# A change to a kernel

A Trainium2 kernel in raw Bass. Each change is traced through the code before it is run; then its result is given, and at the end why.

## The inputs

From the reference program:

~~~python
D_MODEL = 1024
BATCH = 1
SEQ = 512
DEPTH = 1
MIX_WIDTH = D_MODEL
ATTN_WIDTH = D_MODEL // 2
GDN_WIDTH = MIX_WIDTH - ATTN_WIDTH
DIFF_HEAD_DIM = 128
DIFF_QK_DIM = DIFF_HEAD_DIM // 2
DIFF_HEADS = ATTN_WIDTH // DIFF_HEAD_DIM
ATTN_BLOCK = 128
GDN_HEAD_DIM = 128
GDN_HEADS = GDN_WIDTH // GDN_HEAD_DIM
CONV_WIDTH = 4
GDN_CHUNK = 64
IN_COLS = 3 * ATTN_WIDTH + 4 * GDN_WIDTH + 2 * GDN_HEADS
N_KEYS = 128
N_EXPERTS = N_KEYS * N_KEYS
PEER_HEADS = 8
PEER_TOPK = 16
PEER_KEY_DIM = 256
PEER_HALF = PEER_KEY_DIM // 2
PEER_BLOCK = 128
MOD_CHUNKS = 6
NORM_EPS = 1e-6
NEG_INF = -1e30
kernel_name = "hymba_diffattn_gdn_peer_layer"
_drawn_inputs = setup_inputs
def setup_inputs(seed: int = 0) -> dict:
    key = jax.random.key(seed)
    ks = jax.random.split(key, 24)
    D = D_MODEL
    def nrm(k, shape, scale):
        return jax.random.normal(k, shape, jnp.float32) * scale
    dt = jnp.exp(jax.random.uniform(ks[10], (DEPTH, GDN_HEADS), jnp.float32,
                                    minval=math.log(1e-3), maxval=math.log(1e-1)))
    return {
        "x": nrm(ks[0], (BATCH, SEQ, D), 1.0),
        "c": nrm(ks[1], (BATCH, D), 1.0),
        "w_mod": nrm(ks[2], (DEPTH, D, MOD_CHUNKS * D), 0.5 * D ** -0.5),
        "b_mod": nrm(ks[3], (DEPTH, MOD_CHUNKS * D), 0.01),
        "pre_mix_gain": 1.0 + nrm(ks[4], (DEPTH, D), 0.02),
        "post_mix_gain": 1.0 + nrm(ks[5], (DEPTH, D), 0.02),
        "pre_ffn_gain": 1.0 + nrm(ks[6], (DEPTH, D), 0.02),
        "post_ffn_gain": 1.0 + nrm(ks[7], (DEPTH, D), 0.02),
        "w_in": nrm(ks[8], (DEPTH, D, IN_COLS), D ** -0.5),
        "conv_w": nrm(ks[9], (DEPTH, CONV_WIDTH, 3 * GDN_WIDTH), CONV_WIDTH ** -0.5),
        "a_log": jnp.log(jax.random.uniform(ks[11], (DEPTH, GDN_HEADS), jnp.float32,
                                             minval=1.0, maxval=16.0)),
        "dt_bias": dt + jnp.log(-jnp.expm1(-dt)),
        "lambda_q1": nrm(ks[12], (DEPTH, DIFF_QK_DIM), 0.1),
        "lambda_k1": nrm(ks[13], (DEPTH, DIFF_QK_DIM), 0.1),
        "lambda_q2": nrm(ks[14], (DEPTH, DIFF_QK_DIM), 0.1),
        "lambda_k2": nrm(ks[15], (DEPTH, DIFF_QK_DIM), 0.1),
        "attn_norm_gain": 1.0 + nrm(ks[16], (DEPTH, DIFF_HEAD_DIM), 0.02),
        "gdn_norm_gain": 1.0 + nrm(ks[17], (DEPTH, GDN_HEAD_DIM), 0.02),
        "w_out": nrm(ks[18], (DEPTH, MIX_WIDTH, D), MIX_WIDTH ** -0.5),
        "w_query": nrm(ks[19], (DEPTH, D, PEER_HEADS * PEER_KEY_DIM), D ** -0.5),
        "sub_keys": nrm(ks[20], (DEPTH, PEER_HEADS, 2, N_KEYS, PEER_HALF), PEER_HALF ** -0.5),
        "expert_down": nrm(ks[21], (DEPTH, N_EXPERTS, D), D ** -0.5),
        "expert_up": nrm(ks[22], (DEPTH, N_EXPERTS, D), D ** -0.5),
    }
def setup_inputs(seed=0):
    import zlib
    import numpy as np
    out = dict(_drawn_inputs(seed))
    spreads = {}
    factors = {'post_ffn_gain': 8.0, 'lambda_q2': 4.591, 'gdn_norm_gain': 3.018}
    for name, (base, spread) in spreads.items():
        noise = np.random.default_rng([zlib.crc32(name.encode()), seed]).standard_normal(out[name].shape)
        drawn = base * np.exp(spread * noise) if base else spread * noise
        out[name] = __import__('jax').numpy.asarray(drawn.astype(out[name].dtype))
    for name, factor in factors.items():
        out[name] = (out[name] * factor).astype(out[name].dtype)
    return out
~~~

## The kernel

This version passes the check below. Parts that the changes do not touch are left out, as marked.

~~~python
import math
from contextlib import ExitStack
import concourse.bass as bass
from concourse import mybir
F32 = mybir.dt.float32
F32R = mybir.dt.float32r
BF16 = mybir.dt.bfloat16
I32 = mybir.dt.int32
U32 = mybir.dt.uint32
ALU = mybir.AluOpType
ACT = mybir.ActivationFunctionType
AX_X = mybir.AxisListType.X
P = 128
D = 1024
SEQ = 512
KD = D // P
NB = SEQ // P
H = 4
HD = 128
QK = 64
CH = 128
NCH = SEQ // CH
CJ = 64
EPS = 1e-6
NEG = -1e30
LOWEST = -3.4e38
LAMBDA_INIT = 0.8 - 0.6 * math.exp(0.0)
PH = 8
TOPK = 16
N_TILES = 128
T_VA, T_Z, T_KQ, T_GDN, T_OUT, T_QUERY = 0, 4, 8, 16, 28, 36
SLOT0 = T_KQ + 2
N_MOD = 48
T_DOWN = 52
T_UP = T_DOWN + N_TILES
T_ALL = T_UP + N_TILES
RAW = 4
SPLIT = 2
AHEAD = RAW + 2
WSLOT = 4
BEST = [9 + 24 * b for b in range(NB)]
NG = NB - 1
TD = NG * P
ROWS = 8
PICKS = PH * TOPK
APICK = 8
MGROUP = 32
DOWN_BANK = (6, 7, 4, 5)
GATE_TILE = 116
# ... lines 50 to 55 stand in the diff
def mod_order(m):
    half, r = divmod(m, 24)
    return (3 * half + r % 2, r // 2) if r < 16 else (3 * half + 2, r - 16)
def build(nc, x, c, mod_tiles, mod_bias_col, gain_cols, in_tiles,
          ba_w, conv_col, a_log, dt_bias, lambdas, head_gain_cols, out_tiles, query_tiles, keys_t,
          expert_tiles, out):
    act_dram = nc.dram_tensor("act_scratch", (N_TILES, P, SEQ), F32).ap()
    gate_flat = nc.dram_tensor("gate_scratch", (CELLS + NG * P * PICKS,), F32).ap()
    gate_dram = gate_flat[0:CELLS].rearrange("(n p t) -> n p t", n=N_TILES, p=P)
    x1_dram = nc.dram_tensor("x1_scratch", (NB, P, D), F32).ap()
    with ExitStack() as ctx:
        def sem(name):
            return ctx.enter_context(nc.semaphore(name))
        cursor = [17408]
        def at(name, shape, dt, offset=None):
            size = 2 if dt == BF16 else 4
            for n in shape[1:]:
                size *= n
            offset = cursor[0] if offset is None else offset
            cursor[0] = offset + (size + 31) // 32 * 32
            assert cursor[0] <= 229344, (name, cursor[0])
            return nc.alloc_sbuf_tensor_at(name, shape, dt, offset=offset)
        ident = at("ident", [P, P], F32)
        acol = at("acol", [P, 2, KD], F32)
        bcol = at("bcol", [P, 2, KD], F32)
        gaincol = at("gaincol", [P, 4, KD], F32)
        modbcol = at("modbcol", [P, 6, KD], F32)
        small = at("small", [P, 64], F32)
        iota16 = at("iota16", [P, TOPK], BF16)
        iotaN = at("iotaN", [P, P], F32)
        gate_m_at = cursor[0]
        gate_m = at("gate_m", [P, D], F32)
        gate_f = at("gate_f", [P, D], F32)
        raw = at("raw", [P, RAW, D], F32)
        whi = at("whi", [P, SPLIT, D], F32R)
        wlo = at("wlo", [P, SPLIT, D], F32R)
        acts = cursor[0]
        act_hi = at("act_hi", [P, KD, SEQ], F32R)
        act_lo = at("act_lo", [P, KD, SEQ], F32R)
        phase = cursor[0]
        xn = at("xn", [P, NB, D], F32)
        kbeg = at("kbeg", [P, NB, 512], F32, phase)
        kdec = at("kdec", [P, NB, 512], F32)
        modx = at("modx", [P, 4, D], F32, phase)
        l2r = at("l2r", [P, 8, SEQ], F32, phase)
        modr = at("modr", [P, 8, D], F32)
        cursor[0] -= 4 * D * 4
        onat = at("onat", [P, NB, D], F32, cursor[0] - 4 * D * 4)
        xs2 = at("xs2", [P, NB, D], F32, cursor[0] - 4 * D * 4)
        kq = cursor[0]
        kaT = at("kaT", [P, H, SEQ], F32)
        qaT = at("qaT", [P, H, SEQ], F32)
        osq = at("osq", [P, NB * D], F32, kq)
        va_at = cursor[0]
        va = at("va", [P, NB, 512], F32)
        zs = at("zs", [P, NB, 512], F32)
        k_at = cursor[0] + 4 * SEQ * 4
        qkvT = at("qkvT", [P, 12, SEQ], F32)
        u = at("u", [P, NB, 512], F32, cursor[0] - 4 * SEQ * 4)
        t_base = cursor[0]
        Tm = at("Tm", [P, NB, 512], F32)
        TT = at("TT", [P, NB, 512], F32)
        PM = at("PM", [P, NB, 512], F32)
        after_t = cursor[0]
        bias = at("bias", [P, 2, 512], F32, t_base)
        pr = at("pr", [P, 2, 2, 512], F32)
        pT = at("pT", [P, 2, 512], F32)
        rel = at("rel", [P, 512], F32)
        negm = at("negm", [P, 512], F32)
        wk = at("wk", [P, 4, 512], F32, t_base + 2 * 512 * 4)
        vbeta = at("vbeta", [P, NB, 512], F32, after_t)
        c_row = at("c_row", [P, D], F32, after_t + D * 4)
        masks = at("masks", [P, 10, P], F32)
        state = at("state", [P, 512], F32)
        vnew = at("vnew", [P, 512], F32)
        ones = at("ones", [P, P], F32, cursor[0] - 512 * 4)
        mrow = at("mrow", [P, 576], F32, cursor[0] + 3 * P * 4)
        gsm = at("gsm", [P, 288], F32)
        baw = at("baw", [P, KD, 8], F32)
        modcol = at("modcol", [P, 6, KD], F32)
# ... lines 136 to 193 left out
        aout = at("aout", [P, 2, SEQ], F32)
# ... lines 195 to 334 left out
        s_act = sem("gelu_done")
        s_ast = [sem(f"act_stored{i}") for i in range(2)]
# ... lines 337 to 370 left out
        def _(sp):
            dq = sp.dma_start
            dq(c_row[:], c.partition_broadcast(P)).then_inc(s_crow, 16)
            for b in range(NB):
                dq(xn[:, b, :], x[b]).then_inc(s_x, 16)
            for dst, src in [(gaincol[:], gain_cols), (modbcol[:], mod_bias_col), (baw[:], ba_w)]:
                dq(dst, src).then_inc(s_c, 16)
            def load_mod(m):
                if m == 16:
                    sp.wait_ge(s_xT, KD)
                if 8 <= m < 16:
                    sp.wait_ge(s_modu, m - 7)
                if 20 <= m < 24:
                    sp.wait_ge(s_modu, m - 3)
                if m == 24:
                    sp.wait_ge(s_av, H * NB)
                if 26 <= m < 40:
                    sp.wait_ge(s_uw, NB)
                if 32 <= m < 40:
                    sp.wait_ge(s_modu, m - 7)
                dst, landed, _ = mod_slot(m)
                dq(dst, mod_tiles[m]).then_inc(landed, 16)
            def load_raw(n, src):
                if n >= RAW:
                    sp.wait_ge(s_lo, n - RAW + 1)
                dq(raw[:, n % RAW, :], src).then_inc(s_raw[n % RAW], 16)
            for m in range(16):
                load_mod(m)
                if m % 4 == 3:
                    for n in (m // 2 - 1, m // 2):
                        load_raw(n, in_tiles[4 * (n % 2) + n // 2])
            for dst, src in [(mrow[:, 0:48], conv_col),
                             (hgain, head_gain_cols),
                             (alog4, a_log.partition_broadcast(P)),
                             (dt4, dt_bias.partition_broadcast(P)),
                             (lam_in, lambdas.partition_broadcast(P))]:
                dq(dst, src).then_inc(s_hc, 16)
            for n in range(T_KQ, T_OUT):
                for m in range(2 * n, min(2 * n + 2, 24)):
                    load_mod(m)
                load_raw(n, in_tiles[n])
            for n in range(4):
                load_raw(T_OUT + n, out_tiles[n])
            gate_cells = gate_flat[0:CELLS].rearrange("(p q) -> p q", p=P)
            sp.wait_ge(s_zm, 1)
            for q in range(TD * P // (NB * SEQ)):
                dq(gate_cells[:, q * NB * SEQ:(q + 1) * NB * SEQ], zeros[:]).then_inc(s_zst, 16)
            for m in range(24, 32):
                load_mod(m)
            for n in range(4, 8):
                load_raw(T_OUT + n, out_tiles[n])
                for m in range(2 * n + 24, 2 * n + 26):
                    load_mod(m)
            sp.wait_ge(s_on, NB)
            for b in range(NB):
                dq(xn[:, b, :], x[b]).then_inc(s_xr, 16)
            for n in range(4):
                load_raw(T_QUERY + n, query_tiles[n])
            for b in range(NB):
                sp.wait_ge(s_x1[b], 1)
                dq(x1_dram[b], xn[:, b, :]).then_inc(s_x1o, 16)
            sp.wait_ge(s_hlo, 2 * KD)
            sp.wait_ge(s_x1o, 16 * NB)
            dq(keys[:], keys_t).then_inc(s_key, 16)
            for n in range(4, 16):
                load_raw(T_QUERY + n, query_tiles[n])
            for n in range(AHEAD):
                load_raw(T_DOWN + n, expert_tiles[n])
            def down_tiles(t0, count):
                with sp.Fori(0, count // 4) as i:
                    for j in range(4):
                        t = i * 4 + (t0 + j)
                        sp.wait_ge(s_act, t + 1)
                        dq(act_dram[t], aout[:, j % 2, :]).then_inc(s_ast[j % 2], 16)
                        sp.wait_ge(s_lo, t + (T_DOWN + AHEAD - RAW + 1))
                        slot = (T_DOWN + AHEAD + j) % RAW
                        dq(raw[:, slot, :], expert_tiles[t + AHEAD]).then_inc(s_raw[slot], 16)
            def gates_in(t, j):
                dq(a_in[:, j, :], act_dram[t, :, 0:TD]).then_inc(s_ain[j], 16)
                dq(g_in[:, j, :], gate_dram[t]).then_inc(s_gin[j], 16)
            down_tiles(0, 8)
            for m in range(40, N_MOD):
# ... lines 453 to 467 stand in the diff
                    sp.wait_ge(s_lo, t + (T_UP + AHEAD - RAW + 1))
                    dq(raw[:, slot, :], expert_tiles[t + (N_TILES + AHEAD)]).then_inc(s_raw[slot], 16)
                if gates_more:
                    sp.wait_ge(s_cf, t + RAW)
                    gates_in(t + 2 * RAW - 1, (j + RAW - 1) % RAW)
            for r in range(RAW - 1):
                sp.wait_ge(s_cf, r + 1)
                gates_in(r + RAW, r)
            with sp.Fori(0, N_TILES // 4 - 2) as i:
                for j in range(4):
                    up_tile(i * 4 + j, j, True, True)
            for b in range(NB):
                dq(x1[:, b, :], x1_dram[b]).then_inc(s_x1l, 16)
            for t in range(N_TILES - 8, N_TILES):
                up_tile(t, t % 4, t + AHEAD < N_TILES, t + 2 * RAW - 1 < N_TILES)
            for b in FINISH:
                for half in range(2):
                    if b == FINISH[-1] or half == 0:
                        sp.wait_ge(s_yo[b], half + 1)
                    if b == FINISH[-1]:
                        w = slice(half * 512, (half + 1) * 512)
                        dq(out[b][:, w], yo[:, b, w]).then_inc(s_out, 16)
                    elif half == 0:
                        dq(out[b], yo[:, b, :]).then_inc(s_out, 16)
            sp.wait_ge(s_out, 16 * (NB + 1))
        @block.gpsimd
        def _(pool):
            g = nc.gpsimd
            g.memset(ident[:], 0.0)
            g.memset(ones[:], 1.0)
            g.memset(small[:, 0:1], EPS)
            g.iota(xij[:, 0, :], pattern=[[0, P]], base=0, channel_multiplier=1)
            g.iota(xij[:, 1, :], pattern=[[1, P]], base=0, channel_multiplier=0)
            g.iota(rel[:], pattern=[[-1, 512]], base=384, channel_multiplier=1,
                   allow_small_or_imprecise_dtypes=True)
            g.iota(iota16[:], pattern=[[1, TOPK]], base=0, channel_multiplier=0,
                   allow_small_or_imprecise_dtypes=True)
            g.iota(iotaN[:], pattern=[[1, P]], base=0, channel_multiplier=0,
                   allow_small_or_imprecise_dtypes=True)
            g.iota(tokcol, pattern=[[P, NB]], base=0, channel_multiplier=1,
                   allow_small_or_imprecise_dtypes=True)
            g.drain()
            g.affine_select(out=ident[:], in_=ident[:], compare_op=ALU.not_equal, fill=1.0, base=0,
                            pattern=[[-1, P]], channel_multiplier=1).then_inc(s_pool, 1)
            def lo(n, j):
                pool.wait_ge(s_hi, n + 1)
                g.tensor_tensor(wlo[:, j % SPLIT, :], raw[:, j % RAW, :],
                                whi[:, j % SPLIT, :].bitcast(F32), ALU.subtract).then_inc(s_lo, 1)
            def lows(t0, t1):
                with pool.Fori(0, (t1 - t0) // RAW) as i:
                    for j in range(RAW):
                        lo(i * RAW + (t0 + j), t0 + j)
            def by_head(ap):
                return ap.rearrange("p (h n) -> p h n", h=H)
            pool.wait_ge(s_lo, T_KQ)
            lows(T_KQ, T_OUT)
            pool.wait_ge(s_sc, H * NB)
            g.memset(zeros[:], 0.0).then_inc(s_zm, 1)
            pool.wait_ge(s_kg, 2 * NB)
            for t in range(NB):
                q = qkvT[:, 0:H, t * P:(t + 1) * P]
                last = g.tensor_tensor(q, q, by_head(egT[:, t, :]), ALU.mult)
            last.then_inc(s_qg, 1)
            pool.wait_ge(s_uw, NB)
            for c in range(NCH - 1):
                pool.wait_ge(s_st, c + 1)
                g.tensor_tensor(by_head(carried), by_head(state[:]),
                                g_last[:, 4 * c:4 * c + 4].unsqueeze(2).to_broadcast([P, H, P]),
                                ALU.mult).then_inc(s_car, 1)
                if c == 1:
                    pool.wait_ge(s_ams, 2)
                for b in {1: (0,), 2: (1, 2, 3)}.get(c, ()):
                    o = by_head(onat[:, b, 0:512])
                    g.tensor_tensor(o, o, o_ms[:, 8 * b:8 * b + 4].unsqueeze(2).to_broadcast([P, H, P]),
                                    ALU.mult).then_inc(s_ona, 1)
            lows(T_OUT, T_QUERY)
            pool.wait_ge(s_xr, 16 * NB)
            for b in (0, 2):
                pool.wait_ge(s_yg, b // 2 + 1)
                g.tensor_tensor(xn[:, b, :], xn[:, b, :], xs2[:, b, :], ALU.add).then_inc(s_x1[b], 1)
            lows(T_QUERY, T_DOWN)
            for n in range(T_DOWN, T_DOWN + 2):
                pool.wait_ge(s_hi, n + 1)
                g.tensor_tensor(wlo4[:, n % WSLOT, :], raw[:, n % RAW, :],
                                whi4[:, n % WSLOT, :].bitcast(F32), ALU.subtract).then_inc(s_lo, 1)
            act_cells = act_dram.rearrange("n p s -> (n p s)").unsqueeze(1)
            expert_rows = expert_tiles.rearrange("n p d -> (n p) d")
            gate_cells = gate_flat.unsqueeze(1)
            pool.wait_ge(s_zst, 16 * TD * P // (NB * SEQ))
            for b in range(NG):
                for k in range(PICKS):
                    if k % MGROUP == 0:
                        pool.wait_ge(s_mrg, (b * PICKS + k) // MGROUP + 1)
# ... lines 561 to 566 stand in the diff
                        in_=merged[:, b, k:k + 1], in_offset=None).then_inc(s_sct[q % 2], 16)
            def gather_acts(q):
                if q >= 2:
                    pool.wait_ge(s_csp, q - 1)
                for k in range(q * APICK, (q + 1) * APICK):
                    g.indirect_dma_start(
                        out=asp[:, k:k + 1], out_offset=None, in_=act_cells,
                        in_offset=bass.IndirectOffsetOnAxis(ap=idx_act[:, k:k + 1], axis=0)
                    ).then_inc(s_asp[q % 2], 16)
            def gather_rows(q):
                for k in range(q * APICK, (q + 1) * APICK):
                    if k >= ROWS:
                        pool.wait_ge(s_axpy, k - ROWS + 1)
                    g.indirect_dma_start(
                        out=rows[:, k % ROWS, :], out_offset=None, in_=expert_rows,
                        in_offset=bass.IndirectOffsetOnAxis(ap=idx_row[:, k:k + 1], axis=0)
                    ).then_inc(s_rowl[k % ROWS // 2], 16)
            pool.wait_ge(s_idx, 1)
            gather_rows(0)
            for r in range(2):
                pool.wait_ge(s_ast[r], 16 * (N_TILES // 2))
            gather_acts(0)
            for q in range(1, PICKS // APICK):
                gather_acts(q)
                gather_rows(q)
        @block.scalar
        def _(act):
            sc = nc.scalar
            def hi(n):
                raw_wait(act, n)
                if n >= T_DOWN:
                    sc.copy(whi4[:, n % WSLOT, :], raw[:, n % RAW, :]).then_inc(s_hi, 1)
                    return
                if n >= SPLIT:
                    act.wait_ge(s_used, n - SPLIT + 1)
                sc.copy(whi[:, n % SPLIT, :], raw[:, n % RAW, :]).then_inc(s_hi, 1)
            act.wait_ge(s_crow, 16)
            sc.activation(gate_f[:], c_row[:], ACT.Silu).then_inc(s_cc, 1)
            act.wait_ge(s_pool, 1)
            sc.activation(rx[:, 0:1], eps_t, ACT.Sqrt)
            act.wait_ge(s_x, 16 * NB)
            for b in range(2):
                sc.activation(qkvT[:, 0:2, :], xn[:, b, :].rearrange("p (a n) -> p a n", a=2),
                              ACT.Square, accum_out=ssq[:, b:b + 1]).then_inc(s_ssq, 1)
                act.wait_ge(s_ssq, b + 1)
            act.wait_ge(s_xsd, 2)
            sc.activation(rstd, ssq, ACT.Sqrt, scale=1.0 / D, bias=eps_t).then_inc(s_rt, 1)
            act.wait_ge(s_rst, 1)
            for b in range(2):
                last = sc.mul(xn[:, b, :], xn[:, b, :], rstd[:, b:b + 1])
            last.then_inc(s_xs, 1)
            def x_copied(k):
                act.wait_ge(s_xT, k + 1)
                sc.copy(qkvT[:, k, :], bank[k][:]).then_inc(s_xcp, 1)
            def h_made(k):
                act.wait_ge(s_cols, k // 2 + 1)
                if k >= 4:
                    act.wait_ge(s_hlo, k - 3)
                if k < 2:
                    act.wait_ge(s_xT, k + 1)
                else:
                    act.wait_ge(s_xcp, k - 1)
                sc.activation(wk[:, k % 4, :], bank[k][:] if k < 2 else qkvT[:, k, :], ACT.Identity,
                              bias=bcol[:, 0, k:k + 1], scale=acol[:, 0, k:k + 1]).then_inc(s_hf, 1)
                act.wait_ge(s_hf, k + 1)
                sc.copy(act_hi[:, k, :], wk[:, k % 4, :]).then_inc(s_hhi, 1)
            hi(0)
            x_copied(2)
            x_copied(3)
            act.wait_ge(s_c, 16 * 3)
            act.wait_ge(s_xij, 1)
            h_made(0)
            h_made(1)
            hi(1)
            for k in range(4, KD):
                x_copied(k)
            sc.copy(baw_hi[:], baw[:]).then_inc(s_bas, 1)
            hi(2)
            h_made(2)
            h_made(3)
# ... lines 647 to 816 left out
            def y_square(b, half):
                return sc.activation(osq[:, (2 * b + half) * 512:(2 * b + half + 1) * 512],
                                     bank[4 * half + b][:], ACT.Square,
                                     accum_out=ssq2[:, 2 * b + half:2 * b + half + 1])
            for n in range(T_OUT + 4, T_OUT + 6):
                hi(n)
            for b in range(NB):
                y_square(b, 0)
            for n in range(T_OUT + 6, T_QUERY):
                hi(n)
            for b in range(NB + 1):
                if b < NB:
                    if b < NB - 1:
                        act.wait_ge(s_yb, b + 1)
                    else:
                        act.wait_ge(s_used, T_QUERY)
                    y_square(b, 1).then_inc(s_yq, 1)
                if b >= 1:
                    act.wait_ge(s_ym, b)
                    sc.activation(rstd[:, b - 1:b], rstd[:, b - 1:b], ACT.Sqrt).then_inc(s_yr, 1)
            def x1_square(b):
                act.wait_ge(s_x1[b], 1)
                sc.activation(osq[:, b * D:(b + 1) * D], xn[:, b, :], ACT.Square,
                              accum_out=ssq[:, b:b + 1]).then_inc(s_ssq, 1)
            def x1_sqrt(pair):
                act.wait_ge(s_msq, 1 + pair)
                r = rx[:, 2 * pair:2 * pair + 2]
                sc.activation(r, r, ACT.Sqrt).then_inc(s_rt, 1)
            def x1_scale(b):
                act.wait_ge(s_rx, b // 2 + 1)
                sc.mul(xs2[:, b, :], xn[:, b, :], rx[:, b:b + 1]).then_inc(s_xs, 1)
            x1_square(0)
            x1_square(1)
            hi(T_QUERY)
            x1_square(2)
            x1_sqrt(0)
            x1_square(3)
            x1_sqrt(1)
            x1_scale(2)
            hi(T_QUERY + 1)
            shifted(1, hfl2)
            for n in range(16):
                act.wait_ge(s_used, T_QUERY + n + 1)
                if n >= 2:
                    act.wait_ge(s_qs, n - 1)
                sc.copy(qTs[:, n % 2, :], bank[n % 4][:]).then_inc(s_qT, 1)
                hi(T_QUERY + n + 2)
            def hi_of_down(i, j, t0):
                n = T_DOWN + 3 + t0 + j
                act.wait_ge(s_raw[n % RAW], i * 16 + 16 * (n // RAW + 1))
                sc.copy(whi4[:, n % WSLOT, :], raw[:, n % RAW, :]).then_inc(s_hi, 1)
            def gelu_of(i, j, t0, guarded=True):
                act.wait_ge(s_used, i * 4 + (T_DOWN + t0 + j + 1))
                if guarded:
                    act.wait_ge(s_ast[j % 2], i * 32 + 16 * ((t0 + j) // 2))
                sc.activation(aout[:, j % 2, :], bank[DOWN_BANK[j]][:], ACT.Gelu).then_inc(s_act, 1)
            def down_tiles(t0, count):
                with act.Fori(0, count // 4) as i:
                    for j in range(4):
                        hi_of_down(i, j, t0)
                        gelu_of(i, j, t0)
            def picked_exp(b):
                act.wait_ge(s_best, b + 1)
                sc.activation(pick[:, 2, :], best[:].rearrange("p h k -> p (h k)"),
                              ACT.Exp).then_inc(s_gexp, 1)
            hi(T_DOWN + 2)
            for j in range(4):
                hi_of_down(0, j, 0)
                gelu_of(0, j, 0, j >= 2)
            at_tile = 4
            for b in range(NB):
                down_tiles(at_tile, BEST[b] - 1 - at_tile)
                at_tile = BEST[b] - 1
                picked_exp(b)
            down_tiles(at_tile, GATE_TILE - at_tile)
            gate_copy(1)
            down_tiles(GATE_TILE, N_TILES - 4 - GATE_TILE)
            def round_coef(t, j):
                act.wait_ge(s_cf, t + 1)
                sc.copy(chi[:, j % WSLOT, :], coef[:, j % WSLOT, :]).then_inc(s_chi, 1)
# ... lines 897 to 904 stand in the diff
                    round_coef(t + 3, j + 3)
                    n = T_UP + 3 + j
                    act.wait_ge(s_raw[n % RAW], i * 16 + 16 * (n // RAW + 1))
                    sc.copy(whi4[:, n % WSLOT, :], raw[:, n % RAW, :]).then_inc(s_hi, 1)
            with act.Fori(0, N_TILES // 4 - 1) as i:
                for j in range(4):
                    up_ahead(i * 4 + j, i, j, True)
            up_ahead(N_TILES - 4, N_TILES // 4 - 1, 0, True)
            def out_square(b, half):
                w = slice(half * 512, (half + 1) * 512)
                return sc.activation(yo[:, b, w], ysp[:, w] if b == NG else bank[2 * b + half][:],
                                     ACT.Square, accum_out=ssq2[:, 2 * b + half:2 * b + half + 1])
            for n, b in enumerate(FINISH):
                for half in range(2):
                    if b < NG:
                        act.wait_ge(s_yb, NB - 1 + 2 * b + half + 1)
                    elif half == 0:
                        act.wait_ge(s_axpy, PICKS)
                    last = out_square(b, half)
                last.then_inc(s_yq, 1)
                act.wait_ge(s_ym, NB + n + 1)
                sc.activation(rstd[:, b:b + 1], rstd[:, b:b + 1], ACT.Sqrt).then_inc(s_yr, 1)
        @block.tensor
        def _(pe):
            mm = nc.tensor.matmul
            def split_wait(n):
                pe.wait_ge(s_lo, n + 1)
            def column_tile(slot, out_bank, h_low=None, whi=whi, wlo=wlo):
                for k in range(KD):
                    if h_low is not None:
                        pe.wait_ge(s_hlo, h_low + k + 1)
                    w = slice(k * P, (k + 1) * P)
                    mm(out_bank[:], whi[:, slot, w], act_hi[:, k, :], start=(k == 0), stop=False)
                    mm(out_bank[:], whi[:, slot, w], act_lo[:, k, :], start=False, stop=False)
                    last = mm(out_bank[:], wlo[:, slot, w], act_hi[:, k, :], start=False,
                              stop=(k == KD - 1))
                last.then_inc(s_used, 1)
            def natural_tile(slot, q, banks, block_done=None):
                for b in range(NB):
                    for kk in range(2):
                        k = 2 * q + kk
                        w = slice(kk * 512, (kk + 1) * 512)
                        a = slice(b * P, (b + 1) * P)
                        mm(banks[b][:], act_hi[:, k, a], whi[:, slot, w], start=(k == 0), stop=False)
                        mm(banks[b][:], act_hi[:, k, a], wlo[:, slot, w], start=False, stop=False)
                        last = mm(banks[b][:], act_lo[:, k, a], whi[:, slot, w], start=False,
                                  stop=(k == KD - 1))
                    if block_done is not None and b < NB - 1:
                        last.then_inc(block_done, 1)
                last.then_inc(s_used, 1)
            pe.wait_ge(s_pool, 1)
            pe.wait_ge(s_ssq, 1)
            for _ in range(WARM):
                mm(bank[0][:, 0:P], ident[:], ident[:], start=True, stop=True)
            pe.wait_ge(s_xs, 1)
            pe.wait_ge(s_xsd, 3)
            for k in range(KD):
                for b in range(NB):
                    last = nc.tensor.transpose(bank[k][:, b * P:(b + 1) * P],
                                               xn[:, b, k * P:(k + 1) * P], ident[:])
                last.then_inc(s_xT, 1)
            for n in range(T_KQ):
                split_wait(n)
                pe.wait_ge(s_hlo, n // 2 * 2 + 2)
                if n < 2:
                    pe.wait_ge(s_xcp, (2, 6)[n])
                natural_tile(n % SPLIT, n // 2, bank[4:8] if n % 2 else bank[0:4])
            pe.wait_ge(s_nat, NB)
            pe.wait_ge(s_bas, 2)
            for k in range(KD):
                mm(bank[2][0:8, :], baw_hi[:, k, :], act_hi[:, k, :], start=(k == 0), stop=False)
                mm(bank[2][0:8, :], baw_hi[:, k, :], act_lo[:, k, :], start=False, stop=False)
                last = mm(bank[2][0:8, :], baw_lo[:, k, :], act_hi[:, k, :], start=False,
                          stop=(k == KD - 1))
            last.then_inc(s_baT, 1)
            for n in range(T_KQ, SLOT0):
                split_wait(n)
                column_tile(n % SPLIT, bank[n % 2])
            pe.wait_ge(s_bac, 1)
            for b in range(NB):
# ... lines 985 to 1267 left out
            def down_tile(i, j, free):
                t = i * 4 + j
                pe.wait_ge(s_lo, t + (T_DOWN + 1))
                if free:
                    pe.wait_ge(s_act, t - 3)
# ... lines 1273 to 1282 left out
            with pe.Fori(GATE_TILE // 4 - 1, N_TILES // 4) as i:
# ... lines 1284 to 1296 left out
            def up_tile(t, j, start):
                pe.wait_ge(s_lo, t + (T_UP + 1))
                pe.wait_ge(s_clo, t + 1)
                for b in range(NG):
                    if start and b == 2:
                        pe.wait_ge(s_act, N_TILES)
# ... lines 1303 to 1307 left out
            with pe.Fori(1, N_TILES // 4 - 1) as i:
                for j in range(4):
                    up_tile(i * 4 + j, j, False)
            for t in range(N_TILES - 4, N_TILES - LAST):
                up_tile(t, t % 4, False)
            for b in range(NG):
                for half in range(2):
                    for t in range(N_TILES - LAST, N_TILES):
# ... lines 1316 to 1318 left out
                        last = up_half(t, b, half, False, t == N_TILES - 1)
                    last.then_inc(s_yb, 1)
        @block.vector
        def _(dve):
# ... lines 1323 to 1702 left out
            split = [T_DOWN + 2]
# ... lines 1704 to 1743 left out
            def sparse_picks():
                ts(idx_row[:], esp[:], float(N_TILES * P), None, ALU.add)
                ts(idx_act[:], esp[:], float(SEQ), tokcol[:, NG:NB], ALU.mult, ALU.add)
                v.tensor_copy(gsp[:], pick[:, 2, :]).then_inc(s_idx, 1)
            def merge(b):
                for k in range(0, PICKS, 8):
# ... lines 1750 to 1754 left out
                stt(out=spare[:], in0=spare[:], scalar=float(CELLS + b * P * (PICKS - 1)), in1=cell[:],
# ... lines 1756 to 1763 left out
                for k in range(PICKS):
# ... lines 1765 to 1772 left out
            def retrieve(b):
# ... lines 1774 to 1788 left out
                assert split[0] == T_DOWN + BEST[b] + 1, (b, split[0] - T_DOWN)
# ... lines 1790 to 1828 left out
            dve.wait_ge(s_lo, T_DOWN + 2)
# ... lines 1830 to 1865 left out
            for t in range(N_TILES - 3):
                clo_of(t + 3)
                while added < min(PICKS, (t - 4) * 11 // 10):
# ... lines 1869 to 1871 left out
                if t + 5 < N_TILES:
                    coef_of(t + 5)
            while added < PICKS:
# ... lines 1875 to 1896 left out
def kernel(**inputs):
# ... lines 1898 to 1915 left out
    down = a["expert_down"][0].reshape(N_TILES, P, KD, P).transpose(0, 3, 2, 1).reshape(N_TILES, P, D)
    up = a["expert_up"][0].reshape(N_TILES, P, D)
    arrays = {
# ... lines 1919 to 1936 left out
        "expert_tiles": np.concatenate([down, up]),
# ... lines 1938 to 1948 left out
~~~

## The check

Each version is built for the chip and then run in the instruction-level simulator with its race detector on. The run must end, and the outputs must be finite and agree with the reference within bounds. A version can fail by a data race, a semaphore race, a deadlock, NaN or inf, wrong values, a read of memory that it has not written, or a refusal by the build. The simulator fills memory that was never written with NaN and refuses most reads of bytes that still belong to an earlier tile.

## Change 1, to the kernel above

~~~diff
--- before.py
+++ after.py
@@ -50,6 +50,8 @@
 GATE_BANK = (6, 0)
 CELLS = N_TILES * P * TD
 SGROUP = 8
+PER_TILE = 3
+FIRST_PACED = 14
 LAST = 2
 WARM = 10
 FINISH = (3, 0, 1, 2)
@@ -453,15 +455,17 @@
                 load_mod(m)
             down_tiles(8, N_TILES - 12)
             sp.wait_ge(s_idx, 1)
+            for t in range(N_TILES - 4, N_TILES):
+                sp.wait_ge(s_act, t + 1)
+                dq(act_dram[t], aout[:, t % 2, :]).then_inc(s_ast[t % 2], 16)
             for r in range(2):
                 sp.wait_ge(s_sct[r], 8 * PICKS * NG)
             for r in range(2):
-                sp.wait_ge(s_ast[r], 16 * 4)
+                sp.wait_ge(s_ast[r], 16 * (N_TILES // 2))
             for r in range(RAW):
                 gates_in(r, r)
-            down_tiles(N_TILES - 4, 4)
-            for r in range(2):
-                sp.wait_ge(s_ast[r], 16 * (N_TILES // 2))
+            for n in range(N_TILES - 4 + AHEAD, N_TILES + AHEAD):
+                load_raw(T_DOWN + n, expert_tiles[n])
             def up_tile(t, j, raw_more, gates_more):
                 slot = (T_UP + AHEAD + j) % RAW
                 if raw_more:
@@ -561,6 +565,9 @@
                     q = (b * PICKS + k) // SGROUP
                     if k % SGROUP == 0 and q >= 2:
                         pool.wait_ge(s_sct[q % 2], 16 * SGROUP * (q // 2))
+                    pace = FIRST_PACED + (b * PICKS + k) // PER_TILE
+                    if (b * PICKS + k) % PER_TILE == 0 and pace <= N_TILES - 3:
+                        pool.wait_ge(s_act, pace)
                     g.indirect_dma_start(
                         out=gate_cells,
                         out_offset=bass.IndirectOffsetOnAxis(ap=idx_cell[:, b, k:k + 1], axis=0),
@@ -897,8 +904,8 @@
             for j in range(4):
                 hi_of_down(0, j, N_TILES - 4)
                 gelu_of(0, j, N_TILES - 4)
-                if j >= 1:
-                    round_coef(j - 1, j - 1)
+            for j in range(3):
+                round_coef(j, j)
             def up_ahead(t, i, j, more):
                 if more:
                     act.wait_ge(s_used, t + T_UP)
~~~

### Trace

1. Hunks in order.
   - Constants: `PER_TILE = 3` and `FIRST_PACED = 14` are added.
   - SP, after `down_tiles(8, N_TILES - 12)` and the `s_idx` wait: four stores `act_dram[t]` from `aout` for t = 124..127, each behind `s_act >= t+1`. They now stand before the `s_sct` waits. The `s_ast` wait rises from 64 to 1024. `down_tiles(N_TILES - 4, 4)` is removed, and four `load_raw(T_DOWN + n, ...)` for n = 130..133 stand after the `gates_in` calls.
   - Pool: every third scatter waits on `s_act >= 14 + index // 3` while that value is at most 125.
   - ACT: `round_coef(0..2)` moves from inside the loop over the last four down tiles to after it. It touches `s_cf`, `coef`, `chi` and `s_chi`.

2. Numbers: T_DOWN = 52, N_TILES = 128, T_UP = 180, AHEAD = 6, RAW = 4. One removed `down_tiles` trip did four things: wait `s_act >= t+1`, store, wait `s_lo >= t+55`, and load `expert_tiles[t+6]` into raw slot (58 + j) % 4. The two halves were interleaved tile by tile. They are now separated, with all stores first and all loads later.

3. What has been loaded when SP reaches the new store loop? `down_tiles(0, 8)` covers t = 0..7. `down_tiles(8, 116)` covers t = 8..123, and its last trip has t = 120..123. The last load there is `expert_tiles[129]`, global raw number n = 52 + 129 = 181, slot 181 % 4 = 1. Weights of down tiles 124..127 are n = 176..179, so all are already loaded. PE therefore has the raw data for its last tiles.

4. Does ACT need anything further ahead? In its last group, ACT runs for j in 0..3: `hi_of_down(0, j, N_TILES - 4)`, then `gelu_of(0, j, N_TILES - 4)`. The first has `n = T_DOWN + 3 + t0 + j` = 52 + 3 + 124 + j = 179 + j.
   - j = 0: n = 179, slot 3, wait `s_raw[3] >= 16*(44+1)` = 720. Loads with n % 4 = 3 up to 179 are 45, so 720 is reached.
   - j = 1: n = 180, slot 0, wait 16*46 = 736. Loads 0, 4, .., 180 are 46, giving 736.
   - j = 2: n = 181, slot 1, wait 736. Loads 1, .., 181 are 46, giving 736.
   - j = 3: n = 182, slot 2, wait 736. Loads 2, .., 178 are 45, giving 720. The 46th is n = 182, not issued by step 3.

5. Who issues n = 182? `load_raw(T_DOWN + n, expert_tiles[n])` with n = 130 does, the first of the new load loop. SP runs its stream in order. Before that line stand the four store waits, the last being `sp.wait_ge(s_act, t + 1)` at t = 127, thus `s_act >= 128`. After it come `s_sct`, `s_ast >= 1024` and `gates_in`.

6. Who brings `s_act` to 128? `gelu_of` is the only printed increment of it, one per tile. Tile 127 is `gelu_of(0, 3, 124)`, on ACT directly after `hi_of_down(0, 3, 124)`. ACT must therefore pass `s_raw[2] >= 736` first. The gelu group up to tile 126 gives 127 only.

7. Could a different increment of `s_raw[2]` release ACT? The printed increments are `load_raw`, `down_tiles` and `up_tile` on SP. The `up_tile` load `dq(raw[:, slot, :], expert_tiles[t + (N_TILES + AHEAD)])` comes later still. Pool's printed stream has no raw DMA. Count check with the earlier version: at t = 124 SP waited only for `s_act >= 125` and `s_lo >= 179`, then loaded n = 182 well before tile 127's gelu. That confirms that its 46th increment came from this same SP load, so nothing else supplies it.
   The cycle: ACT waits for raw load 182. SP waits for `s_act >= 128` before issuing it. `s_act` 128 comes from ACT's next instruction. This holds on every schedule and does not depend on timing.

8. Can SP get past its earlier waits, so that the hang is really at this place? `s_idx` comes from `sparse_picks` on DVE, whose body is printed though its call is not. SP waited on it at the same place before. The down tiles up to 123 proceed as before on SP. Stores 124 and 125 free `aout` slots 0 and 1 for tiles 126 and 127, since `gelu_of` guards `s_ast[j % 2]` at 16*(124+j)//2-type values: j = 2 wants 16*63 = 1008 on `s_ast[0]`, which stores 0, 2, .., 124 (63 of them) give. Tile 126 can finish and be stored; tile 127 cannot.

9. Does Pool pacing stop earlier? Index 0 waits `s_act >= 14`; index 192 waits 14 + 64 = 78; index 333 waits 14 + 111 = 125, and later ones have pace 126 or more and do not wait. Merging of block b is tied to `retrieve(b)` with BEST = 9, 33, 57, 81, so the merges come from DVE. The tile stream depends on Pool only for `s_lo` up to `T_DOWN + 2`, printed before the scatters; the later `s_lo` increments are not on Pool. Pacing only waits for gelus up to 125, which the stream reaches. No new cycle there from printed lines. `s_act` is monotone by single ACT increments, so `wait_ge` on it is well ordered.

10. The moved `round_coef`: `round_coef(0)` wants `s_cf >= 1`, and coefficients need `gates_in`, which needs `s_sct` on SP. Moving it after tile 127 was needed because SP now waits for `s_act` 128 before `gates_in`. The old place would also have blocked. The move removes that cycle but leaves the one through `hi_of_down` at j = 3.

11. Data hazards of the new order: `aout[:, t % 2, :]` with t = 124..127 equals the gelu's j % 2, and `s_ast` totals are 64 stores of 16 per slot = 1024, matching the new wait. The new `load_raw` waits `s_lo >= n - 3`, i.e. 182 - 3 = 179, the same as before. These are consistent, but the loads are never reached.

12. Weighing: the only certain fault is the wait cycle between SP (`s_act >= 128`) and ACT (`s_raw[2] >= 736` for n = 182). It needs no unseen line: ACT's look-ahead of three tiles reaches raw load 130 relative to T_DOWN, one beyond what `down_tiles` to tile 123 supplies. No printed new access races before it. The forecast is a deadlock near the end of the down phase.

Verdict before the run: it deadlocks (chance of passing: 3 in 100).

### Result

The version deadlocked.

~~~text
DeadlockException: Deadlock detected!
simulate(): machine quiescent with 6 timeline(s) still parked — deadlock:
  Core 0: ACT waits for SP, SP waits for ACT.
  The program has branches, so an instruction said to be still to come may never run.
  Core 0: ACT is stuck at I-4162 (TensorCopy, kernel.py:874): raw_landed2 (Sem102) is 720 and must be >= 736. SP I-597 (DMACopy, kernel.py:398) would add 16, but comes 11 instructions after I-583, where SP is stuck; 2 more instructions would add to it.
  Core 0: SP is stuck at I-583 (DMACopy, kernel.py:460): gelu_done (Sem218) is 127 and must be >= 128. ACT I-4165 (Activation, kernel.py:879) would add 1, but comes 2 instructions after I-4162, where ACT is stuck.
  Core 0: PL is stuck at I-2212 (RegisterMove, just before kernel.py:579): act_stored1 (Sem220) is 1008 and must be >= 1024. SP I-583 (DMACopy, kernel.py:460) would add 16, but SP is stuck at it.
  Core 0: DVE is stuck at I-9818 (EventSemaphore, just before kernel.py:1845): mod_then_act_landed0 (Sem111) is 112 and must be >= 128. SP I-588 (DMACopy, kernel.py:451) would add 16, but comes 3 instructions after I-583, where SP is stuck; 2 more instructions would add to it.
  Core 0: PE is stuck at I-7143 (EventSemaphore, just before kernel.py:1298): split_lo_ready (Sem105) is 180 and must be >= 181. DVE I-9831 (TensorTensor, kernel.py:1715) would add 1, but comes 9 instructions after I-9818, where DVE is stuck; 127 more instructions would add to it.
~~~

## Trying a fix

Step 7 found this cycle. `raw_landed2`, 720 of 736, is its 46th load, n = 182, issued at SP I-597; `gelu_done`, 127 of 128, is the store wait for t = 127 at I-583. The repair issues that one load before this wait.

~~~diff
--- before.py
+++ after.py
@@ -457,4 +457,6 @@
             sp.wait_ge(s_idx, 1)
             for t in range(N_TILES - 4, N_TILES):
+                if t == N_TILES - 1:
+                    load_raw(T_DOWN + t - 3 + AHEAD, expert_tiles[t - 3 + AHEAD])
                 sp.wait_ge(s_act, t + 1)
                 dq(act_dram[t], aout[:, t % 2, :]).then_inc(s_ast[t % 2], 16)
@@ -465,5 +467,5 @@
             for r in range(RAW):
                 gates_in(r, r)
-            for n in range(N_TILES - 4 + AHEAD, N_TILES + AHEAD):
+            for n in range(N_TILES - 3 + AHEAD, N_TILES + AHEAD):
                 load_raw(T_DOWN + n, expert_tiles[n])
             def up_tile(t, j, raw_more, gates_more):
~~~

The moved load is n = 182 in slot 2. Its guard is `s_lo >= 179`, and the message shows 180 with SP at this very wait, so ACT gets 736. Loads 183 to 185 stay behind `gates_in`, because the split that brings `s_lo` to 181 waits for gates on DVE. Totals and slots are unchanged. The remaining risk is a fault in the pacing or the coefficient order over unseen lines, which seems small. Chance of passing: 89 in 100.

The patched version passed the check.

The run confirms that moving load 182 closes the cycle under the check; the patched version was not run on a chip. The patch cures the fault and gives up nothing of the change. "Loads 183 to 185 stay behind `gates_in`, because" is false for 183: its guard is `s_lo >= 180`, already met. Load 182 could also stand after the store of 124, as it did before the change, or before the store loop. The second place rests on left-out DVE lines, which must bring `s_lo` to 179 without that store. The second place was not run.

## Why change 1 failed

The rule is from the code and the message: each engine's stream holds at an unmet wait, so a load placed behind a wait cannot feed the instruction that would satisfy that wait. Before the change, `down_tiles` paired each store with the load six tiles ahead, so the load came after the store of tile 124. The hang page of the Trainium skill lists an unsatisfiable set of semaphore waits as a cause of hangs, so a chip would hang too (not run).

The trace in hindsight. The trace's forecast was right, and steps 4 to 6 decided it.

One slip is in step 7: "`s_act` 128 comes from ACT's next instruction". The message puts that gelu, I-4165, two instructions after the stuck I-4162; the cycle is unchanged. Another is in step 9: indices 334 and 335 still have pace 125, and they do not wait because they are not multiples of 3. Only from index 336 on is the pace 126 or more.

The result settles step 9's pacing doubt: Pool is stuck past the scatters, at `act_stored1` 1008 of 1024. It also supports step 10: DVE waits for a load that stands behind SP's stuck store. Step 10's link from gates to coefficients rested on left-out DVE lines, and step 8 on an unprinted call of `sparse_picks`. The patched version keeps the moved `round_coef`.

To carry over. When a combined store-and-load loop is split so that all the stores come first, compute for each store's wait the highest load its producer needs through its look-ahead, and check that this load does not stand behind that wait in the same stream. Check also the wait in front of each load moved forward.
